# A change to a kernel

A Trainium2 kernel in raw Bass. Each change is traced through the code before it is run; then its result is given, and at the end why.

## The inputs

From the reference program:

~~~python
D_MODEL = 1024
BATCH = 1
SEQ = 128
DEPTH = 1
DEC_BATCH = 1
DEC_SEQ = 1024
PAST_LEN = 128
GRID_W = 64
ML_HEADS = 4
ML_DK = 128
ML_DV = 128
ML_WIDTH = ML_HEADS * ML_DV
HG_HEADS = 4
HG_DK = 128
HG_DV = 128
HG_WIDTH = HG_HEADS * HG_DV
AT_HEADS = 8
AT_KV_HEADS = 2
AT_GROUP = AT_HEADS // AT_KV_HEADS
AT_HD = 64
AT_WIDTH = AT_HEADS * AT_HD
N_BRANCH = 3
BRANCH_W = ML_WIDTH
FFN_HIDDEN = -(-8 * D_MODEL // (3 * 256)) * 256
CHUNK = 64
Q_BLOCK = 128
ROPE_THETA = 10000.0
EPS = 1e-6
IN_SIZES = (ML_HEADS * ML_DK, ML_HEADS * ML_DK, ML_WIDTH, ML_WIDTH, 2 * 2 * ML_HEADS,
            HG_HEADS * HG_DK, 2 * HG_HEADS * HG_DK, HG_WIDTH, HG_WIDTH,
            AT_HEADS * AT_HD, AT_KV_HEADS * AT_HD, AT_KV_HEADS * AT_HD, N_BRANCH * D_MODEL)
IN_COLS = 2 * ML_HEADS * ML_DK + 2 * ML_WIDTH + 4 * ML_HEADS + 3 * HG_HEADS * HG_DK + 2 * HG_WIDTH + (AT_HEADS + 2 * AT_KV_HEADS) * AT_HD + N_BRANCH * D_MODEL
~~~

The reference program's inputs, by name, type and shape:

~~~text
x_prompt: float32 [1, 128, 1024]
x_sample: float32 [1, 1024, 1024]
c: float32 [1, 1024]
cache_k: float32 [1, 1, 128, 2, 64]
cache_v: float32 [1, 1, 128, 2, 64]
state_ml_C: float32 [1, 1, 2, 4, 128, 128]
state_ml_n: float32 [1, 1, 2, 4, 128]
state_ml_m: float32 [1, 1, 2, 4]
state_hg_S: float32 [1, 1, 2, 4, 128, 128]
c_ctx: float32 [1024]
w_ada: float32 [1, 1024, 6144]
b_ada: float32 [1, 6144]
norm1_g: float32 [1, 1024]
norm2_g: float32 [1, 1024]
w_in: float32 [1, 1024, 8464]
ml_gate_b: float32 [1, 2, 2, 4]
ml_norm_g: float32 [1, 512]
hg_lb_logits: float32 [1, 2, 512]
hg_norm_g: float32 [1, 512]
q_norm_g: float32 [1, 64]
k_norm_g: float32 [1, 64]
w_branch: float32 [1, 3, 512, 1024]
w_out: float32 [1, 1024, 1024]
w_ffn_in: float32 [1, 1024, 5632]
w_ffn_out: float32 [1, 2816, 1024]
final_g: float32 [1024]
~~~

## The kernel

This version passes the check below. Parts that the changes do not touch are left out, as marked.

~~~python
from contextlib import ExitStack
import concourse.bass as bass
import numpy as np
from concourse import mybir
F32 = mybir.dt.float32
F32R = mybir.dt.float32r
I32 = mybir.dt.int32
BF16 = mybir.dt.bfloat16
ALU = mybir.AluOpType
ACT = mybir.ActivationFunctionType
AX = mybir.AxisListType
P = 128
D = 1024
KD = D // P
CTX, LAT = 128, 1024
T = CTX + LAT
NT = T // P
TH = T // 3
# ... lines 19 to 24 left out
FFN = 2816
NH = FFN // P
EPS = 1e-6
HALF = 256
UNIT = KD * HALF
NTB = 5
# ... lines 31 to 33 left out
GR = 32 + 4
# ... lines 35 to 37 left out
def three_passes(pe, out, lhs, rhs, first, last):
    for n, (a, b) in enumerate(HL):
        mm = pe.matmul(out, lhs[a], rhs[b], start=first and n == 0, stop=last and n == 2)
    return mm
class Core:
    pass
class Phase:
    def __init__(self, nc, tag):
        self.nc, self.tag, self.stack, self.sems = nc, tag, ExitStack(), []
    def __enter__(self):
        return self
    def __exit__(self, *a):
        self.stack.__exit__(*a)
        self.nc.clear_and_free_semaphores(self.sems)
        self.nc.all_engine_barrier()
    def sb(self, name, shape, dt=F32):
        return self.stack.enter_context(self.nc.sbuf_tensor(f"{self.tag}_{name}", shape, dt))
    def sem(self, name):
        handle = self.nc.alloc_semaphore(f"{self.tag}_{name}")
        self.sems.append(handle)
        return handle
    def block(self):
        return self.stack.enter_context(self.nc.Block())
class Chain:
    def __init__(self, eng, sem):
        self.eng, self.sem, self.n = eng, sem, 0
# ... lines 64 to 79 left out
        mm = pe.matmul(g.ps[r, bank, :], g.sc[:, k, :], w[:, k, :], start=k < 4, stop=k >= KD - 4)
# ... lines 81 to 83 left out
        mm = pe.matmul(cols[:, 8 * b + 2 * t:8 * b + 2 * t + 2], row[:, t * P:t * P + P], g.sel[:], start=True, stop=True)
# ... lines 85 to 87 left out
    bias = g.vcol[:, b0:b0 + 16].unsqueeze(2).broadcast_to([P, 16, 2])
# ... lines 89 to 93 left out
def front(nc, g):
    io, ps = g.io, g.ps
    WL = 2 * P
    WK = WL + 16
    NR = 2
    GROUPS = ((0, 1), (1, 4), (5, 4))
    with Phase(nc, "prj") as ph:
        with nc.sbuf_tensor("prj_xt", [P, NT, D], F32) as xt:
# ... lines 102 to 107 left out
        raw = [ph.sb(f"raw{i}", [P, UNIT]) for i in range(NR)]
        w = [[ph.sb(f"w{n}{i}", [P, KD * 512], F32R) for i in range(2)] for n in ("hi", "lo")]
        stage = ph.sb("tst", [P, 6 * 512])
        tst = [stage[:, 512 * i:512 * i + 512] for i in range(6)]
        junk = stage[:, 1024:2048]
# ... lines 113 to 115 left out
        ss, ms, rstd, half = (ph.sb(n, [P, NT]) for n in ("ss", "ms", "rstd", "half"))
        grow = ph.sb("grow", [98, 512])
        bias, m0 = ph.sb("bias", [GR, 2]), ph.sb("m0", [GR, 1])
# ... lines 119 to 122 left out
        rows_in, pool, squared, rstd_done = ph.sem("rows_in"), ph.sem("pool"), ph.sem("squared"), ph.sem("rstd_done")
        x_in = [ph.sem(f"x_in{i}") for i in range(4)]
# ... lines 125 to 134 left out
        dve, gin, cleared, kept, mg_done = (ph.sem(n) for n in ("dve", "gin", "cleared", "kept", "mg_done"))
# ... lines 136 to 162 left out
        block = ph.block()
        @block.sync
        def _(sp):
            def load(u, src, width):
                if u >= NR:
                    if kinds[u - NR] == "w":
                        sp.wait_ge(lo_done, w_count(u - NR))
                    else:
                        sp.wait_ge(ada_used, a_count(u - NR))
                sp.dma_start(raw[u % NR][:, 0:width], src).then_inc(raw_in[u % NR], 16)
# ... lines 173 to 229 left out
        def _(gp):
            gp.memset(g.ident[:], 0.0).then_inc(pool, 1)
            gp.memset(half[:], -0.5).then_inc(pool, 1)
            gp.wait_ge(pool, 1)
            gp.affine_select(out=g.ident[:], in_=g.ident[:], compare_op=ALU.not_equal, fill=1.0,
                             base=0, pattern=[[-1, P]], channel_multiplier=1).then_inc(ident_done, 1)
            gp.memset(g.sc[:], 0.0).then_inc(sc_clear, 1)
            gp.memset(mg[:], 0.0).then_inc(cleared, 1)
            for n, (t0, nt) in enumerate(GROUPS):
                gp.wait_ge(squared, t0 + nt)
                gp.tensor_scalar(ms[:, t0:t0 + nt], ss[:, t0:t0 + nt], 1.0 / D, EPS, ALU.mult, ALU.add).then_inc(pool, 1)
                gp.wait_ge(pool, 3 + n)
                gp.tensor_tensor(rstd[:, t0:t0 + nt], ms[:, t0:t0 + nt], half[:, t0:t0 + nt], ALU.pow).then_inc(rstd_done, 1)
            gp.wait_ge(turned, 24)
            gp.memset(keep[:], 1.0).then_inc(kept, 1)
            gp.wait_ge(kept, 1)
            gp.memset(keep[0:HEADS, 0:T:P], 0.0).then_inc(kept, 1)
            gp.memset(keep[32:GR, P - 1:T:P], 0.0).then_inc(kept, 1)
# ... lines 248 to 369 left out
            def square(i):
                if i:
                    act.wait_ge(squared, i)
                act.activation(junk, xt[:, i, :], ACT.Square, accum_out=ss[:, i:i + 1]).then_inc(squared, 1)
# ... lines 374 to 571 left out
        self.g, self.first, self.count, self.banks = g, first, count, banks
        self.raw = [ph.sb(f"graw{i}", [P, KD, P]) for i in range(2)]
        self.w = [[ph.sb(f"gw{n}{i}", [P, KD, P], F32R) for i in range(2)] for n in ("hi", "lo")]
# ... lines 575 to 577 left out
        self.hi, self.lo, self.mm, self.ev = (ph.sem(n) for n in ("ghi", "glo", "gmm", "gev"))
        self.at = {"PE": 0, "ACT": 0, "DVE": 0, "SP": 0}
    def _next(self, who, n, most):
        lo = self.at[who]
        self.at[who] = min(lo + n, most)
        return range(lo, self.at[who])
    def load(self, sp, n):
        for j in self._next("SP", n, self.count):
            if j >= 2:
                sp.wait_ge(self.lo, j - 1)
            src = self.g.io["w_bg"][self.first + j].rearrange("p (k n) -> p k n", k=KD)
            sp.dma_start(self.raw[j % 2][:], src).then_inc(self.raw_in[j % 2], 16)
# ... lines 590 to 633 left out
def mlstm(nc, g):
    io, ps = g.io, g.ps
    V1 = DK + 1
    SC, TR, CA, CB, YT, CT = range(6)
    OUT = (4, 0, 4)
    with Phase(nc, "mls") as ph:
# ... lines 640 to 655 left out
        ss, ms, rstd, half = (ph.sb(n, [P, NT]) for n in ("ss", "ms", "rstd", "half"))
# ... lines 657 to 659 left out
        sem = {n: ph.sem(n) for n in ("const", "r6", "wsl", "mol", "mask", "misc", "cols", "dx", "wsx", "qw", "smm", "pw",
                                      "kt", "kw", "cmm", "st", "omm", "dve", "y", "sq", "ss", "ms", "rstd", "yn", "ytm",
                                      "yte", "yout", "cout")}
        gates = Gates(g, ph, 0, 12, (6, 7))
        groups = range(3)
        block = ph.block()
# ... lines 666 to 725 left out
                gp.wait_ge(sem["ms"], h + 1)
                gp.tensor_tensor(rstd[:], ms[:], half[:], ALU.pow).then_inc(sem["rstd"], 1)
# ... lines 728 to 733 left out
                    pe.wait_ge(sem["pw"], 6 * h + 2 * n)
# ... lines 735 to 753 left out
            def out(h, n):
                s = h % 2
                if n == 2:
                    pe.wait_ge(sem["y"], 3 * h + 1)
                for d in range(2):
                    for j in range(3):
                        t = 3 * n + j
                        c = slice(t * P, t * P + P)
                        to = ps[:, OUT[n] + d, j * V1:j * V1 + V1]
                        mm = pe.matmul(to, ub[s][:, d, c], va[s][:, t, :], start=True, stop=t == 0)
                        if t:
                            mm = pe.matmul(to, wsb[:, d, c], st[:, d, t, :], start=False, stop=True)
                    mm.then_inc(sem["omm"], 1)
# ... lines 767 to 787 left out
                pe.wait_ge(sem["pw"], 6 * h + 6)
# ... lines 789 to 839 left out
                        act.wait_ge(sem["ss"], 3 * h + n)
# ... lines 841 to 843 left out
                act.wait_ge(sem["ss"], 3 * h + 3)
                act.activation(ms[:], ss[:], ACT.Copy, bias=EPS, scale=1.0 / DK).then_inc(sem["ms"], 1)
# ... lines 846 to 866 left out
        def _(v):
            link = Chain(v, sem["dve"])
            QS = DK ** -0.5
# ... lines 870 to 877 left out
                                               op0=ALU.mult, op1=ALU.mult).then_inc(sem["pw"], 1)
# ... lines 879 to 934 left out
                        v.wait_ge(sem["ms"], h)
                    v.tensor_reduce(ss[:, three], sq[:], AX.X, ALU.add).then_inc(sem["ss"], 1)
                gates.split(v, 2)
                v.wait_ge(sem["rstd"], h + 1)
# ... lines 939 to 947 left out
def hgrn(nc, g):
    io, ps = g.io, g.ps
    LEVELS = 8
    OUT = (4, 5, 6)
    with Phase(nc, "hgr") as ph:
# ... lines 953 to 964 left out
        ss, ms, rstd, half = (ph.sb(n, [P, NT]) for n in ("ss", "ms", "rstd", "half"))
# ... lines 966 to 968 left out
        sem = {n: ph.sem(n) for n in ("const", "mask", "hfl", "gates", "ini", "lmm", "pc", "upd", "far", "diag", "ktm", "kte",
                                      "smm", "dve", "omm", "sq", "ss", "ms", "rstd", "yn", "ytm", "yte", "yout", "cout", "st")}
        gates = Gates(g, ph, 12, 12, (7,))
        block = ph.block()
# ... lines 973 to 978 left out
            def load(h):
                s = h % 2
                if h >= 2:
                    sp.wait_ge(sem["yout"], 16 * (h - 1))
                tok = lambda c: g.tok_dram[:, h * P + c:h * P + c + P].rearrange("(t p) v -> p t v", p=P)
                for dst, src in ((q[s][:], g.feat_dram[(h + R_HQ) * P:(h + R_HQ) * P + P, :]),
                                 (va[s][:], tok(C_HI)), (hg[s][:], tok(C_HG)),
                                 (s0[s][:, 0, :], io["hg_s0"][0, h * P:h * P + P, :]),
                                 (s0[s][:, 1, :], io["hg_s0"][1, h * P:h * P + P, :]),
                                 (gn[s][:], io["hg_g"][h * P:h * P + P, :])):
                    sp.dma_start(dst, src).then_inc(loaded[s], 16)
# ... lines 990 to 1009 left out
        def _(gp):
            gp.memset(half[:], -0.5).then_inc(sem["const"], 1)
            gp.memset(ad[:], 0.0).then_inc(sem["const"], 1)
            gp.memset(am[:], 0.0).then_inc(sem["const"], 1)
            for h in range(HEADS):
                gp.wait_ge(sem["st"], 6 * h + 6)
                for d in range(2):
                    gp.dma_start(g.outs["hg_s"][d, h * P:h * P + P, :], st[:, d, 0, :]).then_inc(sem["cout"], 16)
                for n in range(3):
                    three = slice(3 * n, 3 * n + 3)
                    gp.wait_ge(sem["ms"], 3 * h + n + 1)
                    gp.tensor_tensor(rstd[:, three], ms[:, three], half[:, three], ALU.pow).then_inc(sem["rstd"], 1)
            gp.wait_ge(sem["cout"], 32 * HEADS)
# ... lines 1023 to 1133 left out
        def _(act):
# ... lines 1135 to 1140 left out
            def work(h):
# ... lines 1142 to 1166 left out
                for n in range(3):
                    for d in range(2):
                        m = 2 * n + d
                        first = 3 * n if d == 0 else 6 - 3 * n
# ... lines 1171 to 1178 left out
                    act.wait_ge(sem["ss"], 3 * h + n + 1)
                    act.activation(ms[:, 3 * n:3 * n + 3], ss[:, 3 * n:3 * n + 3], ACT.Copy, bias=EPS, scale=1.0 / DK
                                   ).then_inc(sem["ms"], 1)
# ... lines 1182 to 1199 left out
        def _(v):
# ... lines 1201 to 1209 left out
            def work(h):
# ... lines 1211 to 1240 left out
                for n in range(3):
                    for d in range(2):
                        m = 2 * n + d
                        first = 3 * n if d == 0 else 6 - 3 * n
# ... lines 1245 to 1271 left out
                        v.wait_ge(sem["ms"], 3 * h - 2 + n)
                    v.tensor_reduce(ss[:, three], sq[:], AX.X, ALU.add).then_inc(sem["ss"], 1)
# ... lines 1274 to 1279 left out
                    v.wait_ge(sem["rstd"], 3 * h + n + 1)
# ... lines 1281 to 1292 left out
def attention(nc, g):
    io, ps = g.io, g.ps
# ... lines 1295 to 1298 left out
    QS = HD ** -0.5
    with Phase(nc, "att") as ph:
# ... lines 1301 to 1304 left out
        kt = [ph.sb(f"kt{n}", [P, KV, NK * P], F32R) for n in ("hi", "lo")]
# ... lines 1306 to 1330 left out
        sem = {n: ph.sem(n) for n in names.split()}
        block = ph.block()
# ... lines 1333 to 1336 left out
        def _(sp):
            tok = lambda c, w: g.tok_dram[:, c:c + w].rearrange("(t p) v -> p t v", p=P)
            with nc.allow_non_contiguous_dma(reason="rows of 64 values"):
                sp.dma_start(kn[:].rearrange("p t h d -> p t (h d)"), tok(C_AK, KV * HD)).then_inc(sem["load"], 16)
# ... lines 1341 to 1364 left out
        def _(gp):
# ... lines 1366 to 1399 left out
        def _(pe):
# ... lines 1401 to 1458 left out
                    pe.wait_ge(sem["on"], n + 1)
# ... lines 1460 to 1465 left out
                pe.wait_ge(sem["on"], 2 * i + 1)
# ... lines 1467 to 1471 left out
            def group(i, kv, more):
# ... lines 1473 to 1511 left out
        def _(act):
# ... lines 1513 to 1528 left out
            for c in range(AH):
                act.activation(prc[:, c * P:c * P + P], ps[:, 4 + c // G, c % G * P:c % G * P + P], ACT.Exp,
                               bias=mxc[:, c:c + 1], scale=QS).then_inc(sem["cex"], 1)
# ... lines 1532 to 1547 left out
            def group(i, kv, more):
                n = 2 * i + kv
                if more:
                    queries(use(i, 0 if kv == 0 else 3), 1 - kv)
                for j in range(NT):
                    act.wait_ge(sem["s2"], 9 * n + j + 1)
                    act.wait_ge(sem["pv"], 9 * n + j + 1)
                    act.activation(pt[j % 3][:], ps[:, ST + j % 3, :], ACT.Exp, scale=QS).then_inc(sem["ex"], 1)
                    if j == 3 and kv == 0:
                        output(use(i, 1), i)
                if more:
                    shifts(use(i, 2 if kv == 0 else 4), 1 - kv)
# ... lines 1560 to 1569 left out
        def _(v):
# ... lines 1571 to 1573 left out
            v.wait_ge(sem["load"], 64)
# ... lines 1575 to 1646 left out
            v.sem_inc(sem["on"], 1)
# ... lines 1648 to 1656 left out
                                ALU.mult).then_inc(sem["on"], 1)
# ... lines 1658 to 1692 left out
def blend(nc, g):
    io, ps = g.io, g.ps
    KB, NB = 4, 3
    with Phase(nc, "mrg") as ph:
        ys = [g.ys0[:], g.zb[:, 0:8 * T].rearrange("p (k t) -> p k t", t=T)]
        raw = [g.wraw[:, 2048 * s:2048 * s + 2048] for s in range(2)]
# ... lines 1699 to 1706 left out
        free = g.merged[:].rearrange("p k t -> p (k t)")
        xin, x1, xs, hm = ([free[:, (2 * n + i) * D:(2 * n + i + 1) * D] for i in range(2)] for n in range(4))
        hm = [x.rearrange("p (k n) -> p k n", k=KD) for x in hm]
        junk = free[:, 8 * D:9 * D]
        ss, ms, rstd = (ph.sb(n, [P, NT]) for n in ("ss", "ms", "rstd"))
        half = ph.sb("half", [P, 1])
        y_in = [ph.sem(f"y_in{k}") for k in range(KB)]
        w_in = [ph.sem(f"w_in{i}") for i in range(2)]
        bg_in = [ph.sem(f"bg_in{i}") for i in range(4)]
        wo_in = [ph.sem(f"wo_in{i}") for i in range(4)]
        x_in = [ph.sem(f"x_in{i}") for i in range(2)]
        x_out = [ph.sem(f"x_out{i}") for i in range(2)]
        y_hi, y_lo, w_hi, w_lo, wo_hi, wo_lo = (ph.sem(n) for n in ("y_hi", "y_lo", "w_hi", "w_lo", "wo_hi", "wo_lo"))
        mm_done, taken, bg_sig, summed, m_hi, m_lo = (ph.sem(n) for n in ("mm_done", "taken", "bg_sig", "summed", "m_hi", "m_lo"))
        dve, g_in, o_mm, gated, x1_done, squared = (ph.sem(n) for n in ("dve", "g_in", "o_mm", "gated", "x1_done", "squared"))
        pool, rstd_done, xs_done, turned = (ph.sem(n) for n in ("pool", "rstd_done", "xs_done", "turned"))
        scaled, h_full, h_hi, h_lo = (ph.sem(n) for n in ("scaled", "h_full", "h_hi", "h_lo"))
        ahead, next_hi = ph.sem("ahead"), ph.sem("next_hi")
        block = ph.block()
        @block.sync
        def _(sp):
# ... lines 1728 to 1755 left out
        def _(gp):
            gp.memset(half[:], -0.5).then_inc(pool, 1)
            for n in range(8 * NB):
                if n >= 4:
                    gp.wait_ge(taken, n - 3)
                gp.dma_start(bg[n % 4], g.bg_dram[n * P:n * P + P, :]).then_inc(bg_in[n % 4], 16)
            for i in range(NT):
                gp.wait_ge(squared, i + 1)
                gp.tensor_scalar(ms[:, i:i + 1], ss[:, i:i + 1], 1.0 / D, EPS, ALU.mult, ALU.add).then_inc(pool, 1)
                gp.wait_ge(pool, i + 2)
                gp.tensor_tensor(rstd[:, i:i + 1], ms[:, i:i + 1], half[:], ALU.pow).then_inc(rstd_done, 1)
        @block.scalar
        def _(act):
            def branch_hi(n, k):
                act.wait_ge(y_in[k], 16 * n)
                act.activation(ys[n % 2][:, k, :], ys[n % 2][:, KB + k, :].bitcast(F32), ACT.Copy).then_inc(y_hi, 1)
            def weight_hi(n, s):
                act.wait_ge(w_in[s], 16 * n)
                act.wait_ge(mm_done, 8 * n + 4 * s - 4)
                act.activation(w[0][s], raw[s], ACT.Copy).then_inc(w_hi, 1)
            def out_hi(k):
                act.wait_ge(wo_in[k % 4], 16 * (k // 4) + 16)
                act.wait_ge(mm_done, 16 if k < 4 else 20 if k < 6 else 24)
                act.activation(wo[k][0], quarter[k % 4], ACT.Copy).then_inc(wo_hi, 1)
            def merged_hi(k):
                act.wait_ge(summed, k + 1)
                act.wait_ge(mm_done, 24)
                act.activation(h[0][:, k, :], g.merged[:, k, :], ACT.Copy).then_inc(m_hi, 1)
# ... lines 1784 to 1805 left out
            def square(i):
                act.wait_ge(x1_done, i + 1)
                act.dma_start(g.x1_dram[i * P:i * P + P, :], x1[i % 2]).then_inc(x_out[i % 2], 16)
                if i:
                    act.wait_ge(squared, i)
                act.activation(junk, x1[i % 2], ACT.Square, accum_out=ss[:, i:i + 1]).then_inc(squared, 1)
                act.wait_ge(rstd_done, i + 1)
                if i >= 2:
                    act.wait_ge(turned, i - 1)
                act.activation(xs[i % 2], x1[i % 2], ACT.Copy, scale=rstd[:, i:i + 1]).then_inc(xs_done, 1)
            def split(i):
                act.wait_ge(h_full, i + 1)
                act.activation(h[0][:, :, i * P:i * P + P], hm[i % 2][:], ACT.Copy).then_inc(h_hi, 1)
# ... lines 1819 to 1824 left out
            act.activation(g.wt[:, 0, :], raw[0], ACT.Copy).then_inc(next_hi, 1)
# ... lines 1826 to 1829 left out
        def _(v):
            link = Chain(v, dve)
            def branch_lo(n, k):
                x = ys[n % 2]
                v.wait_ge(y_hi, KB * (n - 1) + k + 1)
                v.tensor_tensor(x[:, KB + k, :], x[:, KB + k, :].bitcast(F32), x[:, k, :].bitcast(F32), ALU.subtract).then_inc(y_lo, 1)
            def weight_lo(n, s):
                v.wait_ge(w_hi, 2 * (n - 1) + s + 1)
                v.tensor_tensor(w[1][s], raw[s], w[0][s].bitcast(F32), ALU.subtract).then_inc(w_lo, 1)
            def out_lo(k):
                v.wait_ge(wo_hi, k + 1)
                v.tensor_tensor(wo[k][1], quarter[k % 4], wo[k][0].bitcast(F32), ALU.subtract).then_inc(wo_lo, 1)
            def merged_lo(k):
                v.wait_ge(m_hi, k + 1)
                if k == 4:
                    v.wait_ge(summed, KD)
                v.tensor_tensor(h[1][:, k, :], g.merged[:, k, :], h[0][:, k, :].bitcast(F32), ALU.subtract).then_inc(m_lo, 1)
            for n in range(NB):
                for t in range(8):
# ... lines 1849 to 1853 left out
                    into = g.merged[:, t, :]
                    dst = part[t % 2] if n else into
# ... lines 1856 to 1860 left out
                    if n == 2:
                        v.tensor_tensor(into, into, part[t % 2], ALU.add).then_inc(summed, 1)
# ... lines 1863 to 1879 left out
            v.wait_ge(g_in, 32)
            v.wait_ge(m_lo, KD)
            def residual(i):
                who = min(i, 1)
                v.wait_ge(o_mm, i + 1)
                if i >= 2:
                    v.wait_ge(x_out[i % 2], 16 * (i // 2))
                    v.wait_ge(xs_done, i - 1)
                v.tensor_tensor(x1[i % 2].rearrange("p (a n) -> p a n", a=2), ps[:, 2 * (i % 2):2 * (i % 2) + 2, :],
                                g1[:, who, :].rearrange("p (a n) -> p a n", a=2), ALU.mult).then_inc(gated, 1)
                v.wait_ge(gated, i + 1)
                v.wait_ge(x_in[i % 2], 16 * (i // 2) + 16)
                v.tensor_tensor(x1[i % 2], x1[i % 2], xin[i % 2], ALU.add).then_inc(x1_done, 1)
            def modulated(i):
                who = min(i, 1)
# ... lines 1895 to 1902 left out
            def split(i):
                v.wait_ge(h_hi, i + 1)
                v.tensor_tensor(h[1][:, :, i * P:i * P + P], hm[i % 2], h[0][:, :, i * P:i * P + P].bitcast(F32),
                                ALU.subtract).then_inc(h_lo, 1)
# ... lines 1907 to 1918 left out
        def _(pe):
            for m in range(8 * NB):
# ... lines 1921 to 1923 left out
                if n and t % 4 == 0:
                    pe.wait_ge(w_lo, 2 * (n - 1) + s + 1)
                if m >= 2:
                    pe.wait_ge(taken, m - 1)
                ws = [x[s].rearrange("p (k n) -> p k n", k=KB) for x in w]
                for c in range(3):
                    for k in range(KB):
                        mm = three_passes(pe, ps[:, 3 * (t % 2) + c, 0:TH], [x[:, k, t % 4 * P:t % 4 * P + P] for x in ws],
                                          [ys[n % 2][:, KB * b + k, c * TH:(c + 1) * TH] for b in range(2)], k == 0, k == KB - 1)
# ... lines 1933 to 1942 left out
            for i in range(NT):
                if i >= 2:
                    pe.wait_ge(gated, i - 1)
                for k in range(KD):
                    if i == 0:
                        pe.wait_ge(m_lo, k + 1)
                        pe.wait_ge(wo_lo, k + 1)
                    for n in range(2):
                        mm = three_passes(pe, ps[:, 2 * (i % 2) + n, :], [x[:, k, i * P:i * P + P] for x in h],
                                          [x[:, 512 * n:512 * n + 512] for x in wo[k]], k == 0, k == KD - 1)
                mm.then_inc(o_mm, 1)
                if i:
                    turn(i - 1)
            turn(NT - 1)
# ... lines 1957 to 2101 stand in the diff
                            u = 3 * n + (2, 5, 7).index(k)
                            out(j - 1, 1 - s, range(u, u + 1))
            step(0, 0, first=True)
# ... lines 2105 to 2174 stand in the diff
    with ExitStack() as stack:
        g = Core()
        g.io, g.outs = io, outs
        dram = lambda name, shape: nc.dram_tensor(name, shape, F32).ap()
        g.gate_rows = dram("gate_rows", [2, 2 * D])
        g.tok_dram = dram("tok_dram", [T, TW])
        g.feat_dram = dram("feat_dram", [NFQ * HALF, T])
        g.bg_dram = dram("bg_dram", [NBG * HALF, T])
# ... lines 2183 to 2185 left out
        g.x1_dram = dram("x1_dram", [T, D])
        sb = lambda n, s, d=F32: stack.enter_context(nc.sbuf_tensor(n, s, d))
        g.ps = stack.enter_context(nc.psum_tensor("ps", [P, 8, 512], F32))
# ... lines 2189 to 2194 left out
        def operand(hs, name):
            return [hs.enter_context(nc.sbuf_tensor(f"{name}_{n}", [P, KD, T], F32R)) for n in ("hi", "lo")]
        with ExitStack() as hs:
            with nc.sbuf_tensor("hx", [P, 2 * KD * T], F32) as g.hx:
                pass
            g.h = operand(hs, "h")
            front(nc, g)
            mlstm(nc, g)
            hgrn(nc, g)
# ... lines 2204 to 2211 stand in the diff
            pass
        g.xb = sb("xb", [P, KD, T], F32R)
        with nc.sbuf_tensor("zf", [P, 6 * D + 5 * T], F32) as g.zf:
            pass
        g.zb = sb("zb", [P, 6 * D + 5 * T], F32R)
        blend(nc, g)
# ... lines 2218 to 2224 stand in the diff
                                .reshape(n // width, P, k // P * width))
def lay_out(i):
    w_in = np.asarray(i["w_in"])[0]
    o = {}
    at = {}
    pos = 0
    for name, n in (("mq", 512), ("mk", 512), ("mv", 512), ("mo", 512), ("mg", 16), ("hq", 512), ("hf", 1024),
                    ("hi", 512), ("hg", 512), ("aq", 512), ("ak", 128), ("av", 128), ("bg", 3072)):
        at[name] = w_in[:, pos:pos + n]
        pos += n
    aq = at["aq"].reshape(D, KV, AH // KV, HD).transpose(0, 2, 1, 3).reshape(D, AH * HD)
    tok = np.concatenate([at["mv"], at["mo"], at["hi"], at["hg"], aq], axis=1)
    wt = tok.reshape(2, 4, P, NTB, 512).transpose(3, 0, 2, 1, 4).reshape(2 * NTB, P, UNIT)
    last = np.concatenate([at["ak"], at["av"], at["mg"]], axis=1)
    feat = np.concatenate([at["mq"], at["mk"], at["hq"], at["hf"]], axis=1)
    o["w_tok"] = np.ascontiguousarray(wt)
    o["w_tok_last"] = units(last, TLAST)[0]
    o["w_feat"] = units(feat, HALF)
    o["w_bg"] = units(at["bg"], P)
    wa = np.asarray(i["w_ada"])[0].reshape(D, 6, D)
    wa = np.concatenate([wa[:, 0:2], wa[:, 3:5], wa[:, 2:3], wa[:, 5:6]], axis=1).reshape(D, 6 * D)
# ... lines 2246 to 2289 left out
def kernel(**inputs):
# ... lines 2291 to 2294 left out
    io = {name[3:]: nc.dram_tensor(name, a.shape, mybir.dt.from_np(a.dtype), kind="ExternalInput").ap()
          for name, a in arrays.items()}
    outs = {name: nc.dram_tensor(f"out_{name}", shape, F32, kind="ExternalOutput").ap() for name, shape in OUTS}
    build(nc, io, outs)
    r = run_bass_kernel_spmd(nc, [arrays], core_ids=[0]).results[0]
    y_prompt, y_sample, k, v, ml_s, ml_m, hg_s = (np.asarray(r[f"out_{name}"]) for name, _ in OUTS)
# ... lines 2301 to 2305 left out
~~~

## The check

Each version is built for the chip and then run in the instruction-level simulator with its race detector on. The run must end, and the outputs must be finite and agree with the reference within bounds. A version can fail by a data race, a semaphore race, a deadlock, NaN or inf, wrong values, a read of memory that it has not written, or a refusal by the build. The simulator fills memory that was never written with NaN and refuses most reads of bytes that still belong to an earlier tile.

## Change 1, to the kernel above

~~~diff
--- before.py
+++ after.py
@@ -1957,145 +1957,252 @@
 def ffn(nc, g):
     io, ps = g.io, g.ps
     with Phase(nc, "ffn") as ph:
-        raw = [g.wraw[:, UNIT * i:UNIT * i + UNIT] for i in range(2)]
+        raw, raw1 = g.wraw[:, 0:UNIT], g.wraw[:, UNIT:2 * UNIT]
         w = [[g.wt[:, 2 * n + i, :].rearrange("p (k n) -> p k n", k=KD) for i in range(2)] for n in range(2)]
         ow = [[g.zb[:, (2 * n + i) * D:(2 * n + i + 1) * D] for i in range(2)] for n in range(2)]
-        oraw = [g.zf[:, at:at + D] for at in (5 * D + 5 * T, 4 * D)]
+        oraw, g2 = g.zf[:, 5 * D + 5 * T:6 * D + 5 * T], g.zf[:, 4 * D:5 * D]
         gate = g.zf[:, 5 * D:5 * D + T]
         a = [[g.zb[:, 5 * D + (2 * n + i + 1) * T:5 * D + (2 * n + i + 2) * T] for i in range(2)] for n in range(2)]
-        w_in = [ph.sem(f"w_in{i}") for i in range(2)]
-        o_in = [ph.sem(f"o_in{i}") for i in range(2)]
-        w_hi, w_lo, o_hi, o_lo = (ph.sem(n) for n in ("w_hi", "w_lo", "o_hi", "o_lo"))
-        gu_mm = ph.sem("gu_mm")
-        silu = ph.sem("silu")
-        prod = ph.sem("prod")
-        a_hi, a_lo = ph.sem("a_hi"), ph.sem("a_lo")
-        out_mm = ph.sem("out_mm")
-        added = ph.sem("added")
-        cleared = ph.sem("cleared")
+        pw = [g.wrawr[:, UNIT + n * D:UNIT + n * D + D] for n in range(2)]
+        pw_last = [g.wt[:, 2 * n, 0:D] for n in range(2)]
+        fg, g2p = g.wraw[:, 0:D], g.wraw[:, D:2 * D]
+        xp, junk = g.wtf[:, 0, D:2 * D], g.wtf[:, 2, D:2 * D]
+        ss, ms, rstd = (ph.sb(n, [P, NT]) for n in ("ss", "ms", "rstd"))
+        half = ph.sb("half", [P, 1])
+        pool, mean_done = ph.sem("pool"), ph.sem("mean_done")
+        w_in, o_in = ph.sem("w_in"), ph.sem("o_in")
+        w_hi, w_lo, p_hi, p_lo, o_gated, o_hi, o_lo = (ph.sem(n) for n in ("w_hi", "w_lo", "p_hi", "p_lo", "o_gated", "o_hi", "o_lo"))
+        gu_mm, silu, prod, a_hi, a_lo = (ph.sem(n) for n in ("gu_mm", "silu", "prod", "a_hi", "a_lo"))
+        out_mm, added, cleared, x1_in, g2_in, last_in = (ph.sem(n) for n in ("out_mm", "added", "cleared", "x1_in", "g2_in", "last_in"))
+        prompt, squared, rstd_done, y_done, y_out = (ph.sem(n) for n in ("prompt", "squared", "rstd_done", "y_done", "y_out"))
         GATE, UP, OUT = 0, 3, 6
+        L, LS = NH - 1, 1
+        LATE = (0, 3, 1, 4)
         block = ph.block()
         @block.sync
         def _(sp):
-            def load(j, s, wait=True):
-                if wait:
-                    sp.wait_ge(w_lo, j - 1)
-                sp.dma_start(raw[s], io["w_ffn_in"][bass.ds(j, 1)].rearrange("a p n -> (a p) n")).then_inc(w_in[s], 16)
-                if wait:
-                    sp.wait_ge(o_lo, j - 1)
-                sp.dma_start(oraw[s], io["w_ffn_out"][bass.ds(j * P, P), :]).then_inc(o_in[s], 16)
-            for s in range(2):
-                sp.sem_inc(w_in[s], 16)
-            sp.sem_inc(o_in[0], 16)
-            sp.dma_start(oraw[1], io["w_ffn_out"][P:2 * P, :]).then_inc(o_in[1], 16)
-            with sp.Fori(0, NH // 2 - 1) as i:
-                for s in range(2):
-                    load(2 * i + s + 2, s)
+            def load(j):
+                sp.wait_ge(w_lo, j)
+                sp.dma_start(raw, io["w_ffn_in"][bass.ds(j, 1)].rearrange("a p n -> (a p) n")).then_inc(w_in, 16)
+            def load_out(j):
+                sp.wait_ge(o_lo, j)
+                sp.dma_start(oraw, io["w_ffn_out"][bass.ds(j * P, P), :]).then_inc(o_in, 16)
+            sp.sem_inc(w_in, 32)
+            sp.sem_inc(o_in, 16)
+            sp.dma_start(g2, g.gate_rows[1, D:2 * D].partition_broadcast(P)).then_inc(g2_in, 16)
+            for i in range(0, LAT // P, 4):
+                sp.dma_start(g.acc[:, 1 + i:5 + i, :],
+                             g.x1_dram[P + i * P:P + (i + 4) * P, :].rearrange("(t p) d -> p t d", p=P)).then_inc(x1_in, 16)
+            with sp.Fori(0, NH - 2) as i:
+                load(i + 2)
+                load_out(i + 1)
+            sp.wait_ge(o_lo, L)
+            sp.dma_start(oraw, io["w_ffn_out"][L * P:L * P + P, :]).then_inc(o_in, 16)
+            sp.wait_ge(w_lo, NH)
+            sp.dma_start(g2p, g.gate_rows[0, D:2 * D].partition_broadcast(P)).then_inc(last_in, 16)
+            sp.dma_start(xp, g.x1_dram[0:P, :]).then_inc(last_in, 16)
+            sp.dma_start(fg, io["final_g"].partition_broadcast(P)).then_inc(last_in, 16)
+            for i in range(NT):
+                sp.wait_ge(y_done, i + 1)
+                dst = g.outs["y_sample"][i * P - P:i * P, :] if i else g.outs["y_prompt"]
+                sp.dma_start(dst, g.acc[:, i, :]).then_inc(y_out, 16)
+            sp.wait_ge(y_out, 16 * NT)
         @block.gpsimd
         def _(gp):
-            gp.memset(g.acc, 0.0).then_inc(cleared, 1)
-        def times(j, s):
-            return 8 * j + 16 - 8 * s
+            gp.memset(g.acc[:, 0, :], 0.0).then_inc(cleared, 1)
+            gp.memset(half[:], -0.5).then_inc(pool, 1)
+            gp.wait_ge(pool, 1)
+            for i in range(NT):
+                gp.wait_ge(mean_done, i + 1)
+                gp.tensor_tensor(rstd[:, i:i + 1], ms[:, i:i + 1], half[:], ALU.pow).then_inc(rstd_done, 1)
         @block.scalar
         def _(act):
             act.sem_inc(silu, 3)
-            def w_split(j, s, wait=True):
-                act.wait_ge(w_in[s], times(j, s))
-                if wait:
+            def w_split(j, s, first=False):
+                act.wait_ge(w_in, 16 * j + 16)
+                if not first:
                     act.wait_ge(gu_mm, 6 * j - 6)
-                act.activation(w[0][s].rearrange("p k n -> p (k n)"), raw[s], ACT.Copy).then_inc(w_hi, 1)
-            def step(j, s, first=False, last=False):
-                if not last:
-                    w_split(j + 1, 1 - s, not first)
+                act.activation(w[0][s].rearrange("p k n -> p (k n)"), raw1 if first else raw, ACT.Copy).then_inc(w_hi, 1)
+            def gated(j, t, n, first=False):
+                act.wait_ge(gu_mm, 6 * j + n + 1)
+                if not first:
+                    act.wait_ge(a_lo, 3 * j + t - 2)
+                act.activation(gate[:, t * TH:t * TH + TH], ps[:, GATE + t, 0:TH], ACT.Silu).then_inc(silu, 1)
+            def a_split(j, s, t):
+                act.wait_ge(prod, 3 * j + t + 4)
+                act.activation(a[0][s][:, t * TH:t * TH + TH], gate[:, t * TH:t * TH + TH], ACT.Copy).then_inc(a_hi, 1)
+            def prompt_hi(j, s, into, first=False):
+                act.wait_ge(o_in, 16 * j + 16)
+                if first:
+                    act.wait_ge(w_lo, 2)
+                else:
+                    act.wait_ge(out_mm, 18 * j - 16)
+                act.activation(into, oraw, ACT.Copy).then_inc(p_hi, 1)
+            def out_hi(j, s, first=False):
+                act.wait_ge(o_gated, j + 1)
+                if not first:
+                    act.wait_ge(added, 18 * j - 16)
+                act.activation(ow[0][s], oraw, ACT.Copy).then_inc(o_hi, 1)
+            def step(j, s, first=False):
+                w_split(j + 1, 1 - s, first)
                 for t in range(3):
-                    act.wait_ge(gu_mm, 6 * j + t + 1)
-                    if not first:
-                        act.wait_ge(a_lo, 3 * j + t - 2)
-                    act.activation(gate[:, t * TH:t * TH + TH], ps[:, GATE + t, 0:TH], ACT.Silu).then_inc(silu, 1)
+                    gated(j, t, t, first)
                     if t == 0:
-                        act.wait_ge(o_in[s], times(j, s))
-                        if not first:
-                            act.wait_ge(added, 18 * j - 16)
-                        act.activation(ow[0][s], oraw[s], ACT.Copy).then_inc(o_hi, 1)
+                        prompt_hi(j, s, pw[0], first)
+                    if t == 1:
+                        out_hi(j, s, first)
                 for t in range(3):
-                    act.wait_ge(prod, 3 * j + t + 4)
-                    act.activation(a[0][s][:, t * TH:t * TH + TH], gate[:, t * TH:t * TH + TH], ACT.Copy).then_inc(a_hi, 1)
+                    a_split(j, s, t)
             act.sem_inc(w_hi, 1)
             step(0, 0, first=True)
             with act.Fori(0, NH // 2 - 1) as i:
                 for s in range(2):
                     step(2 * i + 1 + s, 1 - s)
-            step(NH - 1, 1, last=True)
+            act.wait_ge(gu_mm, 6 * L)
+            act.wait_ge(o_in, 16 * NH)
+            act.activation(pw_last[0], oraw, ACT.Copy).then_inc(p_hi, 1)
+            out_hi(L, LS)
+            for t in range(3):
+                gated(L, t, 2 * t)
+                a_split(L, LS, t)
+            for i in range(NT):
+                if i:
+                    act.wait_ge(added, 18 * L + 2 * i + 4)
+                else:
+                    act.wait_ge(prompt, 4)
+                act.activation(junk, g.acc[:, i, :], ACT.Square, scale=1.0 / 32.0, accum_out=ss[:, i:i + 1]).then_inc(squared, 1)
+                act.wait_ge(squared, i + 1)
+                act.activation(ms[:, i:i + 1], ss[:, i:i + 1], ACT.Copy, bias=EPS).then_inc(mean_done, 1)
         @block.vector
         def _(v):
             v.sem_inc(prod, 3)
             v.sem_inc(added, 2)
-            def w_split(j, s):
+            def w_split(j, s, first=False):
                 v.wait_ge(w_hi, j + 1)
-                v.tensor_tensor(w[1][s].rearrange("p k n -> p (k n)"), raw[s],
+                v.tensor_tensor(w[1][s].rearrange("p k n -> p (k n)"), raw1 if first else raw,
                                 w[0][s].rearrange("p k n -> p (k n)").bitcast(F32), ALU.subtract).then_inc(w_lo, 1)
-            def add(j, us):
+            def add(n, u, bank):
+                dst = g.acc[:, u // 2, u % 2 * 512:u % 2 * 512 + 512]
+                v.wait_ge(out_mm, n + u + 1)
+                v.tensor_tensor(dst, dst, ps[:, bank, :], ALU.add).then_inc(added, 1)
+            def adds(j, us):
                 for u in us:
-                    dst = g.acc[:, u // 2, u % 2 * 512:u % 2 * 512 + 512]
-                    v.wait_ge(out_mm, 18 * j + u + 1)
-                    v.tensor_tensor(dst, dst, ps[:, OUT + u % 2, :], ALU.add).then_inc(added, 1)
-            def times_up(j, t):
+                    add(18 * j, u, OUT + u % 2)
+            def prompt_lo(j, s, hi, lo):
+                v.wait_ge(p_hi, j + 1)
+                v.tensor_tensor(lo, oraw, hi.bitcast(F32), ALU.subtract).then_inc(p_lo, 1)
+                v.wait_ge(p_lo, j + 1)
+                v.tensor_tensor(oraw, oraw, g2, ALU.mult).then_inc(o_gated, 1)
+            def out_lo(j, s):
+                v.wait_ge(o_hi, j + 1)
+                v.tensor_tensor(ow[1][s], oraw, ow[0][s].bitcast(F32), ALU.subtract).then_inc(o_lo, 1)
+            def times_up(j, t, n):
                 r = slice(t * TH, t * TH + TH)
-                v.wait_ge(gu_mm, 6 * j + t + 4)
+                v.wait_ge(gu_mm, 6 * j + n + 1)
                 v.wait_ge(silu, 3 * j + t + 4)
                 v.tensor_tensor(gate[:, r], gate[:, r], ps[:, UP + t, 0:TH], ALU.mult).then_inc(prod, 1)
             def a_split(j, s, t):
                 r = slice(t * TH, t * TH + TH)
                 v.wait_ge(a_hi, 3 * j + t + 1)
                 v.tensor_tensor(a[1][s][:, r], gate[:, r], a[0][s][:, r].bitcast(F32), ALU.subtract).then_inc(a_lo, 1)
-            def step(j, s, first=False, last=False):
+            def step(j, s, first=False):
                 if not first:
-                    add(j - 1, range(0, 3))
-                if not last:
-                    w_split(j + 1, 1 - s)
+                    adds(j - 1, range(0, 3))
+                w_split(j + 1, 1 - s, first)
                 if not first:
-                    add(j - 1, range(3, 6))
-                v.wait_ge(o_hi, j + 1)
-                v.tensor_tensor(ow[1][s], oraw[s], ow[0][s].bitcast(F32), ALU.subtract).then_inc(o_lo, 1)
+                    adds(j - 1, range(3, 6))
+                prompt_lo(j, s, pw[0], pw[1])
                 if not first:
-                    add(j - 1, range(6, 9))
+                    adds(j - 1, range(6, 9))
+                out_lo(j, s)
                 for t in range(3):
                     u = 9 + 3 * t
                     if not first:
-                        add(j - 1, range(u, u + 2))
-                    times_up(j, t)
+                        adds(j - 1, range(u, u + 2))
+                    times_up(j, t, 3 + t)
                     if not first:
-                        add(j - 1, range(u + 2, u + 3))
+                        adds(j - 1, range(u + 2, u + 3))
                     a_split(j, s, t)
             v.sem_inc(w_lo, 1)
+            v.wait_ge(g2_in, 16)
+            step(0, 0, first=True)
             v.wait_ge(cleared, 1)
-            step(0, 0, first=True)
+            v.wait_ge(x1_in, 32)
             with v.Fori(0, NH // 2 - 1) as i:
                 for s in range(2):
                     step(2 * i + 1 + s, 1 - s)
-            step(NH - 1, 1, last=True)
-            add(NH - 1, range(18))
+            def last_add(u):
+                add(18 * L, u, OUT + u % 2 if u < 9 else LATE[(u - 9) % 4])
+            def residual():
+                v.wait_ge(last_in, 48)
+                v.wait_ge(added, 18 * L + 4)
+                v.tensor_tensor(g.acc[:, 0, :], g.acc[:, 0, :], g2p, ALU.mult).then_inc(prompt, 2)
+                v.wait_ge(prompt, 2)
+                v.tensor_tensor(g.acc[:, 0, :], g.acc[:, 0, :], xp, ALU.add).then_inc(prompt, 2)
+            def norm(i):
+                v.wait_ge(rstd_done, i + 1)
+                v.scalar_tensor_tensor(out=g.acc[:, i, :], in0=g.acc[:, i, :], scalar=rstd[:, i:i + 1], in1=fg,
+                                       op0=ALU.mult, op1=ALU.mult).then_inc(y_done, 1)
+            prompt_lo(L, LS, pw_last[0], pw_last[1])
+            out_lo(L, LS)
+            times_up(L, 0, 1)
+            a_split(L, LS, 0)
+            last_add(0)
+            last_add(1)
+            residual()
+            last_add(2)
+            times_up(L, 1, 3)
+            a_split(L, LS, 1)
+            last_add(3)
+            last_add(4)
+            norm(0)
+            last_add(5)
+            last_add(6)
+            last_add(7)
+            norm(1)
+            last_add(8)
+            times_up(L, 2, 5)
+            a_split(L, LS, 2)
+            last_add(9)
+            norm(2)
+            last_add(10)
+            last_add(11)
+            norm(3)
+            last_add(12)
+            last_add(13)
+            norm(4)
+            last_add(14)
+            last_add(15)
+            norm(5)
+            last_add(16)
+            last_add(17)
+            for i in (6, 7, 8):
+                norm(i)
         @block.tensor
         def _(pe):
             def out(j, s, us):
                 for u in us:
                     tile = u // 2
                     if u == 0:
+                        pe.wait_ge(p_lo, j + 1)
+                    if u == 2:
                         pe.wait_ge(o_lo, j + 1)
                     if u % 6 == 0:
                         pe.wait_ge(a_lo, 3 * j + u // 6 + 1)
                     pe.wait_ge(added, 18 * j + u + 1)
+                    ws = [pw[0], pw[1]] if u < 2 else [x[s] for x in ow]
                     three_passes(pe, ps[:, OUT + u % 2, :], [x[s][:, tile * P:tile * P + P] for x in a],
-                                 [x[s][:, u % 2 * 512:u % 2 * 512 + 512] for x in ow], True, True).then_inc(out_mm, 1)
+                                 [x[:, u % 2 * 512:u % 2 * 512 + 512] for x in ws], True, True).then_inc(out_mm, 1)
+            def group(j, s, up, t, k):
+                return three_passes(pe, ps[:, (UP if up else GATE) + t, 0:TH], [x[s][:, k, up * P:up * P + P] for x in w],
+                                    [x[:, k, t * TH:t * TH + TH] for x in g.h], k == 0, k == KD - 1)
             def step(j, s, first=False):
                 pe.wait_ge(w_lo, j + 1)
                 for n in range(6):
                     t = n % 3
                     pe.wait_ge(silu if n < 3 else prod, 3 * j + t + 1)
                     for k in range(KD):
-                        mm = three_passes(pe, ps[:, (GATE if n < 3 else UP) + t, 0:TH],
-                                          [x[s][:, k, n // 3 * P:n // 3 * P + P] for x in w],
-                                          [x[:, k, t * TH:t * TH + TH] for x in g.h], k == 0, k == KD - 1)
+                        mm = group(j, s, n // 3, t, k)
                         if k == KD - 1:
                             mm.then_inc(gu_mm, 1)
                         if k in (2, 5, 7) and not first:
@@ -2105,70 +2212,38 @@
             with pe.Fori(0, NH // 2 - 1) as i:
                 for s in range(2):
                     step(2 * i + 1 + s, 1 - s)
-            step(NH - 1, 1)
-            out(NH - 1, 1, range(18))
-def finish(nc, g):
-    io = g.io
-    with Phase(nc, "fin") as ph:
-        x1 = g.yf
-        free = g.xf[:].rearrange("p k t -> p (k t)")
-        g2, fg = free[:, 0:2 * D].rearrange("p (a n) -> p a n", a=2), free[:, 2 * D:3 * D]
-        out = [free[:, (3 + i) * D:(4 + i) * D] for i in range(3)]
-        junk = free[:, 6 * D:7 * D]
-        ss, ms, rstd = (ph.sb(n, [P, NT]) for n in ("ss", "ms", "rstd"))
-        half = ph.sb("half", [P, 1])
-        g_in, x_in, y_out = ph.sem("g_in"), [ph.sem(f"x_in{i}") for i in range(3)], ph.sem("y_out")
-        gated, summed, squared, pool, rstd_done, y_done = (ph.sem(n) for n in ("gated", "summed", "squared", "pool",
-                                                                             "rstd_done", "y_done"))
-        y_outs = [ph.sem(f"y_out{i}") for i in range(3)]
-        block = ph.block()
-        @block.sync
-        def _(sp):
-            for who in range(2):
-                sp.dma_start(g2[:, who, :], g.gate_rows[who, D:2 * D].partition_broadcast(P)).then_inc(g_in, 16)
-            for n in range(3):
-                sp.dma_start(x1[:, 3 * n:3 * n + 3, :],
-                             g.x1_dram[3 * n * P:3 * (n + 1) * P, :].rearrange("(t p) d -> p t d", p=P)).then_inc(x_in[n], 16)
-            sp.dma_start(fg, io["final_g"].partition_broadcast(P)).then_inc(g_in, 16)
-            for i in range(NT):
-                sp.wait_ge(y_done, i + 1)
-                dst = g.outs["y_sample"][i * P - P:i * P, :] if i else g.outs["y_prompt"]
-                sp.dma_start(dst, out[i % 3]).then_inc(y_outs[i % 3], 16)
-            for s in y_outs:
-                sp.wait_ge(s, 48)
-        @block.gpsimd
-        def _(gp):
-            gp.memset(half[:], -0.5).then_inc(pool, 1)
-            for i in range(NT):
-                gp.wait_ge(squared, i + 1)
-                gp.tensor_scalar(ms[:, i:i + 1], ss[:, i:i + 1], 1.0 / D, EPS, ALU.mult, ALU.add).then_inc(pool, 1)
-                gp.wait_ge(pool, i + 2)
-                gp.tensor_tensor(rstd[:, i:i + 1], ms[:, i:i + 1], half[:], ALU.pow).then_inc(rstd_done, 1)
-        @block.scalar
-        def _(act):
-            for i in range(NT):
-                act.wait_ge(summed, i + 1)
-                if i:
-                    act.wait_ge(squared, i)
-                act.activation(junk, x1[:, i, :], ACT.Square, accum_out=ss[:, i:i + 1]).then_inc(squared, 1)
-        @block.vector
-        def _(v):
-            def total(i):
-                v.tensor_tensor(g.acc[:, i, :], g.acc[:, i, :], g2[:, min(i, 1), :], ALU.mult).then_inc(gated, 1)
-                v.wait_ge(x_in[i // 3], 16)
-                v.wait_ge(gated, i + 1)
-                v.tensor_tensor(x1[:, i, :], x1[:, i, :], g.acc[:, i, :], ALU.add).then_inc(summed, 1)
-            v.wait_ge(g_in, 48)
-            total(0)
-            total(1)
-            for i in range(NT):
-                if i + 2 < NT:
-                    total(i + 2)
-                v.wait_ge(rstd_done, i + 1)
-                if i >= 3:
-                    v.wait_ge(y_outs[i % 3], 16 * (i // 3))
-                v.scalar_tensor_tensor(out=out[i % 3], in0=x1[:, i, :], scalar=rstd[:, i:i + 1], in1=fg,
-                                       op0=ALU.mult, op1=ALU.mult).then_inc(y_done, 1)
+            def last_out(u):
+                tile, n = u // 2, slice(u % 2 * 512, u % 2 * 512 + 512)
+                if u == 0:
+                    pe.wait_ge(p_lo, NH)
+                    pe.wait_ge(o_lo, NH)
+                if u % 6 == 0:
+                    pe.wait_ge(a_lo, 3 * L + u // 6 + 1)
+                if u < 9:
+                    bank = OUT + u % 2
+                    pe.wait_ge(added, 18 * L + u + 1)
+                else:
+                    bank = LATE[(u - 9) % 4]
+                    if u >= 13:
+                        pe.wait_ge(added, 18 * L + u - 1)
+                for j in (L - 1, L):
+                    s = j % 2
+                    ws = [x[s] for x in ow] if u >= 2 else pw if j < L else pw_last
+                    mm = three_passes(pe, ps[:, bank, :], [x[s][:, tile * P:tile * P + P] for x in a],
+                                      [x[:, n] for x in ws], j < L, j == L)
+                mm.then_inc(out_mm, 1)
+            pe.wait_ge(w_lo, NH)
+            for n in range(6):
+                up, t = n % 2, n // 2
+                pe.wait_ge(prod if up else silu, 3 * L + t + 1)
+                for k in range(KD):
+                    mm = group(L, LS, up, t, k)
+                    if k == KD - 1:
+                        mm.then_inc(gu_mm, 1)
+                    if n >= 3 and k in (2, 5, 7):
+                        last_out(3 * (n - 3) + (2, 5, 7).index(k))
+            for u in range(9, 18):
+                last_out(u)
 OUTS = [("y_prompt", [CTX, D]), ("y_sample", [LAT, D]), ("k", [CTX, KV * HD]), ("v", [CTX, KV * HD]),
         ("ml_s", [2, HEADS * P, DK + 1]), ("ml_m", [HEADS, 2]), ("hg_s", [2, HEADS * P, DK])]
 def build(nc, io, outs):
@@ -2204,8 +2279,12 @@
         with nc.sbuf_tensor("yf", [P, NT, D], F32) as g.yf:
             pass
         g.ys0 = sb("ys0", [P, KD, T], F32R)
+        with nc.sbuf_tensor("wtf", [P, 4, UNIT], F32) as g.wtf:
+            pass
         g.wt = sb("wt", [P, 4, UNIT], F32R)
-        g.wraw = sb("wraw", [P, 2 * UNIT])
+        with nc.sbuf_tensor("wraw", [P, 2 * UNIT], F32) as g.wraw:
+            pass
+        g.wrawr = sb("wrawr", [P, 2 * UNIT], F32R)
         attention(nc, g)
         g.merged = sb("merged", [P, KD, T])
         with nc.sbuf_tensor("xf", [P, KD, T], F32) as g.xf:
@@ -2218,7 +2297,6 @@
         g.h = [g.ys0, g.xb]
         g.acc = g.merged[:].rearrange("p k t -> p (k t)").rearrange("p (t d) -> p t d", d=D)
         ffn(nc, g)
-        finish(nc, g)
 def units(a, width):
     k, n = a.shape
     return np.ascontiguousarray(a.reshape(k // P, P, n // width, width).transpose(2, 1, 0, 3)
~~~

### Trace

1. The diff, hunk by hunk.
 - ffn buffers: `raw`/`raw1` are the halves of `g.wraw`; `pw` is a view of the second half through `wrawr`; `pw_last` is `wt[:, 0 and 2, 0:D]`; `xp` is `wtf[:, 0, D:2D]`; `junk` is `wtf[:, 2, D:2D]`; `fg`, `g2p` are the first half of `wraw`; `g2` is zf 4D..5D; one `oraw`.
 - SP: single-buffer loads on `w_in` and `o_in`, `x1` into `g.acc` tiles 1 to 8, tail loads on `last_in`, output stores.
 - Pool: clears `acc` tile 0 only, writes `half`, computes the `rstd` powers.
 - ACT: `prompt_hi`, `out_hi`, a separate last step, squares and means.
 - DVE: `prompt_lo`, gating of `oraw` by `g2`, last adds, `residual`, `norm`.
 - PE: `pw` for u 0 and 1, interleaved last step, `last_out` on banks 6, 7 and `LATE`.
 - `finish` removed; `wtf`/`wrawr` alias tensors added.

2. Weight loads. `sp.sem_inc(w_in, 32)` then loads 2..21 give 32 + 20·16 = 352, and `w_split(j)` waits 16j+16: 32 for j=1, 48 for j=2, 352 for j=21. Does load(j) overwrite `raw` early? It waits `w_lo` ≥ j. `v.sem_inc(w_lo, 1)` plus splits 1..j-1 make exactly j, so the previous content is split. One load is in flight at a time, which fits the Trainium skill's DMA engine page on one semaphore for one slot.

3. Output weight loads. `o_in` starts at 16 and loads 1..21 bring it to 352; `prompt_hi(j)` waits 16j+16. load_out(j) waits `o_lo` ≥ j, which is out_lo(j-1). `oraw` is read by ACT, then DVE subtracts and, after `p_lo`, multiplies in place; `out_hi` waits `o_gated` ≥ j+1, and `out_lo` waits `o_hi`. These accesses are ordered.

4. Does `pw[0]` overwrite `raw1` while it is still read? `prompt_hi(0)` waits `w_lo` ≥ 2, which is split 1 by DVE, itself after ACT's `w_hi`. Later trips wait `out_mm` ≥ 18j-16 = 18(j-1)+2, so u 0 and 1 of the previous step have been read. Closed.

5. Does the interleaving deadlock in a middle trip, j=10? ACT's `prompt_hi(10)` needs `gu_mm` 61 and `out_mm` 164; PE issues u 0 and 1 of step 9 at k 2 and 5 of group 0. DVE's `prompt_lo` follows adds 3..5, issued in group 1, and depends on nothing in group 2. `out_lo` follows adds 6..8 and needs ACT's second `gated`, `gu_mm` 62. PE groups 2 and 3 themselves wait only on `silu` and `prod` values of the previous step; the outputs inside them also wait on `added`, and u=6 on `a_lo`. No cycle.

6. `ow` slots: `out_hi(j)` waits `added` ≥ 18j-16; with the seed of 2 that is 18(j-1) adds, all of steps 0..j-2, so slot j%2 is free.

7. Accumulator start. DVE runs `step(0, 0, first=True)` without adds, then waits `cleared` and `x1_in` 32. The stores to `x1_dram` lie in the earlier phase; the lines that end it are left out.

8. The tail views of `wt`. `w` slot 0 is `wt[:, 0, :]` (hi) and `wt[:, 2, :]` (lo). The loop calls `step(2 * i + 1 + s, 1 - s)`; its last trip, i=9, s=1, is j=20 in slot 0. Weight 21 is in slot 1. ACT writes `pw_last[0]` after `act.wait_ge(gu_mm, 6 * L)` = 126, after all six groups of step 20. That one closes, and `pw_last[1]` follows through `p_hi`.

9. `xp` is the other half of the same slot: elements 1024..2047 of `wt[:, 0, :]`. In the [P, 8, 256] view those are k = 4..7 of the hi part of weight 20. Which waits stand before `sp.dma_start(xp, g.x1_dram[0:P, :])`? They are `sp.wait_ge(o_lo, L)` and `sp.wait_ge(w_lo, NH)`, besides the earlier loads.
 - `w_lo` = 22: the seed 1 and splits 1..21. Split 21 is made in DVE's step 20 by `w_split(j + 1, 1 - s, first)`, after ACT's split that waited `gu_mm` ≥ 6·21-6 = 120, only the end of step 19.
 - `o_lo` = 21: out_lo(20), also in DVE's step 20, before its `times_up` calls.

10. How far has PE got at that point? DVE's step 20 does adds 6..8 of step 19 before `out_lo(20)`. u=8 is issued after the last pass of group n=2, so groups 0..2 are past. Groups 3, 4 and 5 of step 20 then still run `group(j, s, n // 3, t, k)`, whose `x[s][:, k, up * P:up * P + P]` reads columns 128..255 of each k, k = 4..7 included, from slot 0. They wait on `prod` and outputs 9..17 of step 19, with DVE's later `adds` in between.

11. Does anything else hold the DMA? SP's tail waits on neither `gu_mm` nor `out_mm`. The `oraw` load before it waits only on `o_lo`; queue order on SP does not make that load complete first, and it would not order PE. `g2p`, issued just before, goes to `wraw` D..2D, free once `w_lo` is 22. PE waits on `w_lo`, not on `last_in`; only DVE's `residual` waits on that. So the DMA write of `xp` and PE's reads in groups 3..5 of step 20 are unordered. The names differ (`wtf`, `wt`), but the bytes are the same if the alias is as declared: `with nc.sbuf_tensor("wtf", ...)` closes before `g.wt` takes the same shape, the pattern `zf`/`zb` already uses.

12. Remaining places. `fg` and `g2p` in `raw` are safe after `w_lo` 22. `LATE` banks: u=9..12 use 0, 3, 1, 4, whose readers finish before `a_lo` 3L+2, waited at u=6; u≥13 waits for the add of u-4. `residual` waits `added` 18L+4, that is u 0 and 1 of the last step. `junk` is written only once `prompt` is 4 or further adds are done, after the last step began. `norm(i)` waits `rstd_done` i+1. The values are consistent: tile 0 gets `g2p` and `xp` late, tiles 1..8 get `g2` in the weights.

13. Weighing. Buffers, counts and arithmetic elsewhere close. The `xp` load is ordered only behind two semaphores that DVE raises in the middle of step 20, while PE has three groups of that step left to read from the overwritten half. No edge exists on any schedule, and in ordinary timing the DMA lands during those groups. Wrong prompt or sample values could follow, but the unordered write against PE's reads is met first; the forecast is a data race in SBUF.

Verdict before the run: it fails with a data race (chance of passing: 4 in 100).

### Result

The version failed with a data race.

~~~text
RaceCondition: Single-core race (core 0)
WRITE(wtf) without proper synchronization with prior op READ(wt) which is PE instruction #14013, but this WRITE is only synchronized with PE instructions through #13996. The current op is SDMA packets on HWDGE queue of SP (qSPDynamicHW) engines 0,1,2,3,4,5,6,7,8,9,10,11,12,13,14,15 (#286 on engine 0).
Prior Instruction I-16046 :  PE Matmult out=[dt.float32@ps_set+1536:[[4096, 128], [1, 384]]] in=[dt.float32r@xb_set+4608:[[9216, 128], [1, 384]], dt.float32r@wt_set+1152:[[8192, 128], [1, 128]]] start_tensor_calc=False stop_tensor_calc=False tile_size=(128, 128) tile_position=(0, 0) 
Current Instruction I-14815 :  SP DMACopy out=[dt.float32@wtf_set+1024:[[8192, 128], [1, 1024]]] in=[dt.float32@x1_dram_set:[[1024, 128], [1, 1024]]] queue=qSPDynamicHW mode=Copy oob_is_err=True cce_op=AluOpType.bypass single_packet=False ant_dge_precooked=True  update:S[ffn_last_in]+=16
~~~

## Trying a fix

Steps 9 to 11 found it. PE's `wt_set+1152` is k=4, columns 128..255, hi slot 0; `ps_set+1536` is bank 3, group 3 of step 20. SP's `wtf_set+1024` is `xp`, under `ffn_last_in`. The load must wait for `gu_mm` 126.

~~~diff
--- before.py
+++ after.py
@@ -2001,4 +2001,5 @@
             sp.wait_ge(w_lo, NH)
             sp.dma_start(g2p, g.gate_rows[0, D:2 * D].partition_broadcast(P)).then_inc(last_in, 16)
+            sp.wait_ge(gu_mm, 6 * L)
             sp.dma_start(xp, g.x1_dram[0:P, :]).then_inc(last_in, 16)
             sp.dma_start(fg, io["final_g"].partition_broadcast(P)).then_inc(last_in, 16)
@@ -2068,5 +2069,5 @@
             for i in range(NT):
                 if i:
-                    act.wait_ge(added, 18 * L + 2 * i + 4)
+                    act.wait_ge(added, 18 * (L - 1) + 2 * i + 4)
                 else:
                     act.wait_ge(prompt, 4)
@@ -2133,8 +2134,8 @@
                     step(2 * i + 1 + s, 1 - s)
             def last_add(u):
-                add(18 * L, u, OUT + u % 2 if u < 9 else LATE[(u - 9) % 4])
+                add(18 * (L - 1), u, OUT + u % 2 if u < 9 else LATE[(u - 9) % 4])
             def residual():
                 v.wait_ge(last_in, 48)
-                v.wait_ge(added, 18 * L + 4)
+                v.wait_ge(added, 18 * (L - 1) + 4)
                 v.tensor_tensor(g.acc[:, 0, :], g.acc[:, 0, :], g2p, ALU.mult).then_inc(prompt, 2)
                 v.wait_ge(prompt, 2)
@@ -2156,13 +2157,13 @@
             last_add(3)
             last_add(4)
-            norm(0)
             last_add(5)
             last_add(6)
             last_add(7)
-            norm(1)
             last_add(8)
             times_up(L, 2, 5)
             a_split(L, LS, 2)
             last_add(9)
+            norm(0)
+            norm(1)
             norm(2)
             last_add(10)
@@ -2222,9 +2223,9 @@
                 if u < 9:
                     bank = OUT + u % 2
-                    pe.wait_ge(added, 18 * L + u + 1)
+                    pe.wait_ge(added, 18 * (L - 1) + u + 1)
                 else:
                     bank = LATE[(u - 9) % 4]
                     if u >= 13:
-                        pe.wait_ge(added, 18 * L + u - 1)
+                        pe.wait_ge(added, 18 * (L - 1) + u - 1)
                 for j in (L - 1, L):
                     s = j % 2
~~~

`gu_mm` 126 follows PE's last read of slot 0 and needs nothing from SP's tail. Two hidden deadlocks are mended too. Only steps 0..19 are output before the tail, so its base is 360, not 378. ACT reaches the squares after `prod` 3L+6, which DVE raised only after `norm(0)`. Both norms now follow `times_up(L, 2, 5)`. The risk is another tail ordering or value fault never yet run. Chance of passing: 84 in 100.

The patched version passed the check.

The run confirms the patch as a whole; no hunk was tested alone, and it was not run on a chip. It cures the race: `xp` now waits for step 20's last read. The hang repairs rest on the counts and on the order of each engine's code. It gives up `norm(0)` and `norm(1)` among the earlier adds. The `fg` load, queued behind `xp`, now waits for `gu_mm` as well; it could stand before that wait.

## Why change 1 failed

An overwrite by another engine than its readers needs a wait or an all-engine barrier that covers every earlier reader; the rule comes from the message. Before the change, `finish` loaded `x1` in a phase of its own, behind the `all_engine_barrier` that ends `ffn`.

The second rule is that a threshold must be reachable from the increments that come before it, without the waiter's own later work. A merged last output raises its semaphore once for two steps.

On the chip the race could replace weights still to be read: the Trainium skill's overview page says engines synchronise only through semaphores. By the counts below, a run of the unpatched version would also hang in its tail.

The trace in hindsight. The forecast was right; steps 9 to 11 decided it. Step 12 is false: "`residual` waits `added` 18L+4, that is u 0 and 1 of the last step". That is 382, while those adds give 2 + 360 + 2 = 364; the total ends at 380. So step 13's "counts and arithmetic elsewhere close" is false: PE's `last_out(0)` asks for 379 with 362 reached, and DVE's `norm(0)` stood before the `times_up(L, 2, 5)` that ACT needs before its squares. Step 12's "u≥13 waits for the add of u-4" is false for the same reason: at u = 13 the wait asks for 390, while that add brings `added` to 372. By the counts and the order of the code these waits hang whether or not the race is there; no run showed it, since the patched version mended them together with the race. Step 7 rested on left-out lines. The alias in step 11 is settled by the message.

To carry over. When a late load reuses part of a weight buffer through an alias, check that its wait covers the matmuls that last read those bytes, directly or through a semaphore raised after them, not only the split that filled a buffer. When a last step merges two, recount every threshold from the increments actually issued, and follow each engine's order to see that none waits for its own later work.
